# Regrouping the PE work of the indexer dots, the q/k head norms and the sampled-key logits

A Trainium2 kernel in raw Bass, reviewed for correctness before it was run.

## The reference

~~~python
import math
import jax, jax.numpy as jnp
from jax import lax
import numpy as np
D_MODEL = 2048
BATCH = 1
SEQ = 256
DEPTH = 2
DEC_BATCH = 8
DEC_SEQ = 1
PAST_LEN = 2048
PAGE_SIZE = 128
SSM_W = 1024
SSM_GROUP = 16
SSM_GROUPS = SSM_W // SSM_GROUP
SSM_P = 64
DT_MIN = 0.001
DT_MAX = 0.1
N_HEADS = 8
N_KV_HEADS = 4
HEAD_DIM = 128
GQA_GROUP = N_HEADS // N_KV_HEADS
ATT_W = N_HEADS * HEAD_DIM
KV_W = N_KV_HEADS * HEAD_DIM
N_IDX_HEADS = 16
IDX_DIM = 64
IDX_SCALE = (IDX_DIM * N_IDX_HEADS) ** -0.5
TOPK_MAX = 256
Q_BLOCK = 128
ROPE_THETA = 10000.0
N_BRANCH = 2
BR_W = SSM_W
IN_SIZES = (SSM_W, ATT_W, KV_W, KV_W, N_IDX_HEADS * IDX_DIM, IDX_DIM, N_IDX_HEADS)
IN_COLS = SSM_W + ATT_W + 2 * KV_W + N_IDX_HEADS * IDX_DIM + IDX_DIM + N_IDX_HEADS + N_BRANCH * D_MODEL
D_FF = -(-8 * D_MODEL // (3 * 256)) * 256
EPS = 1e-6
kernel_name = "hybrid_s5_dsa_gated_decoder_step"
def rmsnorm(x, g):
    xf = x.astype(jnp.float32)
    y = xf * lax.rsqrt(jnp.mean(xf * xf, axis=-1, keepdims=True) + EPS)
    return (y * g.astype(jnp.float32)).astype(x.dtype)
def rope(x, pos):
    half = x.shape[-1] // 2
    freqs = ROPE_THETA ** (-jnp.arange(half, dtype=jnp.float32) / half)
    ang = pos.astype(jnp.float32)[:, None] * freqs[None, :]
    cos = jnp.cos(ang)[None, :, None, :]
    sin = jnp.sin(ang)[None, :, None, :]
    xf = x.astype(jnp.float32)
    x1, x2 = xf[..., :half], xf[..., half:]
    return jnp.concatenate([x1 * cos - x2 * sin, x2 * cos + x1 * sin], axis=-1).astype(x.dtype)
def s5_discretize(a_re, a_im, log_dt, b_re, b_im):
    dt = jnp.exp(log_dt.astype(jnp.float32))[:, None]
    lr, li = a_re.astype(jnp.float32), a_im.astype(jnp.float32)
    mag = jnp.exp(lr * dt)
    ab_re, ab_im = mag * jnp.cos(li * dt), mag * jnp.sin(li * dt)
    zr, zi = ab_re - 1.0, ab_im
    den = lr * lr + li * li
    fr = (zr * lr + zi * li) / den
    fi = (zi * lr - zr * li) / den
    br, bi = b_re.astype(jnp.float32), b_im.astype(jnp.float32)
    bb_re = fr[..., None] * br - fi[..., None] * bi
    bb_im = fr[..., None] * bi + fi[..., None] * br
    return ab_re, ab_im, bb_re, bb_im
def s5_combine(e1, e2):
    a1r, a1i, b1r, b1i = e1
    a2r, a2i, b2r, b2i = e2
    return (a2r * a1r - a2i * a1i, a2r * a1i + a2i * a1r,
            a2r * b1r - a2i * b1i + b2r, a2r * b1i + a2i * b1r + b2i)
def s5_scan(u, h0_re, h0_im, a_re, a_im, log_dt, b_re, b_im, c_re, c_im, d):
    nb, s = u.shape[0], u.shape[1]
    uf = u.astype(jnp.float32).reshape(nb, s, SSM_GROUPS, SSM_GROUP)
    ab_re, ab_im, bb_re, bb_im = s5_discretize(a_re, a_im, log_dt, b_re, b_im)
    bu_re = jnp.einsum('bsgw,gpw->bsgp', uf, bb_re)
    bu_im = jnp.einsum('bsgw,gpw->bsgp', uf, bb_im)
    h0r, h0i = h0_re.astype(jnp.float32), h0_im.astype(jnp.float32)
    bu_re = bu_re.at[:, 0].add(ab_re * h0r - ab_im * h0i)
    bu_im = bu_im.at[:, 0].add(ab_re * h0i + ab_im * h0r)
    aa_re = jnp.broadcast_to(ab_re, bu_re.shape)
    aa_im = jnp.broadcast_to(ab_im, bu_im.shape)
    _, _, h_re, h_im = lax.associative_scan(s5_combine, (aa_re, aa_im, bu_re, bu_im), axis=1)
    y = (jnp.einsum('bsgp,gwp->bsgw', h_re, c_re.astype(jnp.float32))
         - jnp.einsum('bsgp,gwp->bsgw', h_im, c_im.astype(jnp.float32)))
    y = y.reshape(nb, s, SSM_W) + d.astype(jnp.float32) * u.astype(jnp.float32)
    return y.astype(u.dtype), h_re[:, -1], h_im[:, -1]
def sparse_attend(q, q_idx, w_idx, q_pos, k_idx_all, gather_kv):
    nb, t = q.shape[0], q.shape[1]
    n_keys = k_idx_all.shape[1]
    topk = min(TOPK_MAX, n_keys // 4)
    dots = jnp.einsum('bthd,bsd->bths', q_idx.astype(jnp.float32), k_idx_all.astype(jnp.float32))
    score = jnp.einsum('bth,bths->bts', w_idx.astype(jnp.float32), jax.nn.relu(dots)) * IDX_SCALE
    admissible = jnp.arange(n_keys)[None, :] <= q_pos[:, None]
    score = jnp.where(admissible[None], score, -jnp.inf)
    top_val, top_idx = lax.top_k(score, topk)
    valid = jnp.isfinite(top_val)
    k_sel, v_sel = gather_kv(top_idx)
    qg = q.reshape(nb, t, N_KV_HEADS, GQA_GROUP, HEAD_DIM).astype(jnp.float32)
    logits = jnp.einsum('btkgd,btnkd->btkgn', qg, k_sel.astype(jnp.float32)) * (HEAD_DIM ** -0.5)
    logits = jnp.where(valid[:, :, None, None, :], logits, -jnp.inf)
    p = jax.nn.softmax(logits, axis=-1)
    o = jnp.einsum('btkgn,btnkd->btkgd', p, v_sel.astype(jnp.float32))
    return o.reshape(nb, t, ATT_W).astype(q.dtype)
def attend_prompt(q, k, v, q_idx, k_idx, w_idx, pos):
    nb, s = q.shape[0], q.shape[1]
    n_blocks = s // Q_BLOCK
    bidx = jnp.arange(nb)[:, None, None]
    def gather(idx):
        return k[bidx, idx], v[bidx, idx]
    def to_blocks(a):
        return jnp.moveaxis(a.reshape((nb, n_blocks, Q_BLOCK) + a.shape[2:]), 1, 0)
    def one_block(args):
        qb, qib, wb, pb = args
        return sparse_attend(qb, qib, wb, pb, k_idx, gather)
    out = lax.map(one_block, (to_blocks(q), to_blocks(q_idx), to_blocks(w_idx), pos.reshape(n_blocks, Q_BLOCK)))
    return jnp.moveaxis(out, 0, 1).reshape(nb, s, ATT_W)
def make_sample_attend(cache_k_l, cache_v_l, cache_kidx_l, page_table):
    def attend(q, k_new, v_new, q_idx, k_idx_new, w_idx, pos):
        nb, t = q.shape[0], q.shape[1]
        past = page_table.shape[1] * PAGE_SIZE
        kidx_past = cache_kidx_l[page_table].reshape(nb, past, IDX_DIM)
        k_idx_all = jnp.concatenate([kidx_past.astype(k_idx_new.dtype), k_idx_new], axis=1)
        bidx = jnp.arange(nb)[:, None, None]
        def gather(idx):
            in_past = (idx < past)[..., None, None]
            pidx = jnp.minimum(idx, past - 1)
            phys = page_table[bidx, pidx // PAGE_SIZE]
            off = pidx % PAGE_SIZE
            nidx = jnp.clip(idx - past, 0, t - 1)
            ks = jnp.where(in_past, cache_k_l[phys, off].astype(k_new.dtype), k_new[bidx, nidx])
            vs = jnp.where(in_past, cache_v_l[phys, off].astype(v_new.dtype), v_new[bidx, nidx])
            return ks, vs
        return sparse_attend(q, q_idx, w_idx, pos, k_idx_all, gather)
    return attend
def trunk_layer(x, pos, h0_re, h0_im, attend, norm_mix, w_in, q_norm, k_norm,
                a_re, a_im, log_dt, b_re, b_im, c_re, c_im, d, w_glu, w_branch, w_out,
                norm_ffn, w_ffn_up, w_ffn_down):
    nb, s = x.shape[0], x.shape[1]
    xn = rmsnorm(x, norm_mix)
    proj = xn @ w_in
    u, q, k, v, qi, ki, wi, gl = jnp.split(proj, np.cumsum(IN_SIZES).tolist(), axis=-1)
    q = rope(rmsnorm(q.reshape(nb, s, N_HEADS, HEAD_DIM), q_norm), pos)
    k = rope(rmsnorm(k.reshape(nb, s, N_KV_HEADS, HEAD_DIM), k_norm), pos)
    v = v.reshape(nb, s, N_KV_HEADS, HEAD_DIM)
    qi = rope(qi.reshape(nb, s, N_IDX_HEADS, IDX_DIM), pos)
    ki = rope(ki.reshape(nb, s, 1, IDX_DIM), pos)[:, :, 0]
    y_att = attend(q, k, v, qi, ki, wi, pos)
    y_ssm, h_re, h_im = s5_scan(u, h0_re, h0_im, a_re, a_im, log_dt, b_re, b_im, c_re, c_im, d)
    y_ssm = jax.nn.gelu(y_ssm)
    y_ssm = y_ssm * jax.nn.sigmoid(y_ssm @ w_glu)
    gates = jax.nn.sigmoid(gl.astype(jnp.float32)).reshape(nb, s, N_BRANCH, D_MODEL)
    merged = gates[:, :, 0] * (y_ssm @ w_branch[0]) + gates[:, :, 1] * (y_att @ w_branch[1])
    x = x + merged.astype(x.dtype) @ w_out
    hn = rmsnorm(x, norm_ffn)
    gate, up = jnp.split(hn @ w_ffn_up, 2, axis=-1)
    x = x + (jax.nn.silu(gate) * up) @ w_ffn_down
    return x, k, v, ki, h_re, h_im
def setup_inputs(seed: int = 0) -> dict:
    key = jax.random.key(seed)
    ks = jax.random.split(key, 32)
    n_pages = PAST_LEN // PAGE_SIZE
    n_used = DEC_BATCH * n_pages
    n_pool = n_used + max(1, n_used // 4)
    f32 = jnp.float32
    def nrm(k, shape, scale=1.0):
        return jax.random.normal(k, shape, f32) * scale
    page_table = jax.random.permutation(ks[7], n_pool)[:n_used].reshape(DEC_BATCH, n_pages).astype(jnp.int32)
    a_im_base = math.pi * jnp.arange(SSM_P, dtype=f32)
    return {
        "x_prompt": nrm(ks[0], (BATCH, SEQ, D_MODEL)),
        "x_sample": nrm(ks[1], (DEC_BATCH, DEC_SEQ, D_MODEL)),
        "cache_k": nrm(ks[2], (DEPTH, n_pool, PAGE_SIZE, N_KV_HEADS, HEAD_DIM)),
        "cache_v": nrm(ks[3], (DEPTH, n_pool, PAGE_SIZE, N_KV_HEADS, HEAD_DIM)),
        "cache_kidx": nrm(ks[4], (DEPTH, n_pool, PAGE_SIZE, IDX_DIM)),
        "state_ssm_re": nrm(ks[5], (DEPTH, DEC_BATCH, SSM_GROUPS, SSM_P), 0.1),
        "state_ssm_im": nrm(ks[6], (DEPTH, DEC_BATCH, SSM_GROUPS, SSM_P), 0.1),
        "page_table": page_table,
        "norm_mix": 1.0 + nrm(ks[8], (DEPTH, D_MODEL), 0.02),
        "w_in": nrm(ks[9], (DEPTH, D_MODEL, IN_COLS), D_MODEL ** -0.5),
        "q_norm": 1.0 + nrm(ks[10], (DEPTH, HEAD_DIM), 0.02),
        "k_norm": 1.0 + nrm(ks[11], (DEPTH, HEAD_DIM), 0.02),
        "ssm_a_re": -0.5 + nrm(ks[12], (DEPTH, SSM_GROUPS, SSM_P), 0.01),
        "ssm_a_im": a_im_base + nrm(ks[13], (DEPTH, SSM_GROUPS, SSM_P), 0.01),
        "ssm_log_dt": jax.random.uniform(ks[14], (DEPTH, SSM_GROUPS), f32, math.log(DT_MIN), math.log(DT_MAX)),
        "ssm_b_re": nrm(ks[15], (DEPTH, SSM_GROUPS, SSM_P, SSM_GROUP), (2 * SSM_GROUP) ** -0.5),
        "ssm_b_im": nrm(ks[16], (DEPTH, SSM_GROUPS, SSM_P, SSM_GROUP), (2 * SSM_GROUP) ** -0.5),
        "ssm_c_re": nrm(ks[17], (DEPTH, SSM_GROUPS, SSM_GROUP, SSM_P), SSM_P ** -0.5),
        "ssm_c_im": nrm(ks[18], (DEPTH, SSM_GROUPS, SSM_GROUP, SSM_P), SSM_P ** -0.5),
        "ssm_d": nrm(ks[19], (DEPTH, SSM_W)),
        "w_glu": nrm(ks[20], (DEPTH, SSM_W, SSM_W), SSM_W ** -0.5),
        "w_branch": nrm(ks[21], (DEPTH, N_BRANCH, BR_W, D_MODEL), BR_W ** -0.5),
        "w_out": nrm(ks[22], (DEPTH, D_MODEL, D_MODEL), D_MODEL ** -0.5),
        "norm_ffn": 1.0 + nrm(ks[23], (DEPTH, D_MODEL), 0.02),
        "w_ffn_up": nrm(ks[24], (DEPTH, D_MODEL, 2 * D_FF), D_MODEL ** -0.5),
        "w_ffn_down": nrm(ks[25], (DEPTH, D_FF, D_MODEL), D_FF ** -0.5),
    }
def reference(x_prompt, x_sample, cache_k, cache_v, cache_kidx, state_ssm_re, state_ssm_im, page_table,
              norm_mix, w_in, q_norm, k_norm, ssm_a_re, ssm_a_im, ssm_log_dt, ssm_b_re, ssm_b_im,
              ssm_c_re, ssm_c_im, ssm_d, w_glu, w_branch, w_out, norm_ffn, w_ffn_up, w_ffn_down):
    nb = x_prompt.shape[0]
    pos_p = jnp.arange(x_prompt.shape[1], dtype=jnp.int32)
    pos_s = PAST_LEN + jnp.arange(x_sample.shape[1], dtype=jnp.int32)
    h_zero = jnp.zeros((nb, SSM_GROUPS, SSM_P), jnp.float32)
    xp, xs = x_prompt, x_sample
    kp_l, vp_l, kip_l, hrp_l, hip_l = [], [], [], [], []
    ks_l, vs_l, kis_l, hrs_l, his_l = [], [], [], [], []
    for l in range(DEPTH):
        lp = (norm_mix[l], w_in[l], q_norm[l], k_norm[l], ssm_a_re[l], ssm_a_im[l], ssm_log_dt[l],
              ssm_b_re[l], ssm_b_im[l], ssm_c_re[l], ssm_c_im[l], ssm_d[l], w_glu[l], w_branch[l],
              w_out[l], norm_ffn[l], w_ffn_up[l], w_ffn_down[l])
        xp, kp, vp, kip, hrp, hip = trunk_layer(xp, pos_p, h_zero, h_zero, attend_prompt, *lp)
        attend_s = make_sample_attend(cache_k[l], cache_v[l], cache_kidx[l], page_table)
        xs, kss, vss, kis, hrs, his = trunk_layer(xs, pos_s, state_ssm_re[l], state_ssm_im[l], attend_s, *lp)
        kp_l.append(kp); vp_l.append(vp); kip_l.append(kip); hrp_l.append(hrp); hip_l.append(hip)
        ks_l.append(kss); vs_l.append(vss); kis_l.append(kis); hrs_l.append(hrs); his_l.append(his)
    return (xp, xs,
            jnp.stack(kp_l), jnp.stack(vp_l), jnp.stack(kip_l), jnp.stack(hrp_l), jnp.stack(hip_l),
            jnp.stack(ks_l), jnp.stack(vs_l), jnp.stack(kis_l), jnp.stack(hrs_l), jnp.stack(his_l))
_drawn_inputs = setup_inputs
def setup_inputs(seed=0):
    import zlib
    import numpy as np
    out = dict(_drawn_inputs(seed))
    spreads = {}
    factors = {'q_norm': 8.0, 'k_norm': 2.804, 'ssm_a_re': 4.375}
    for name, (base, spread) in spreads.items():
        noise = np.random.default_rng([zlib.crc32(name.encode()), seed]).standard_normal(out[name].shape)
        drawn = base * np.exp(spread * noise) if base else spread * noise
        out[name] = __import__('jax').numpy.asarray(drawn.astype(out[name].dtype))
    for name, factor in factors.items():
        out[name] = (out[name] * factor).astype(out[name].dtype)
    return out
~~~

## The kernel before

This version passed the check below.

Parts that the change does not touch are left out, as marked.

~~~python
from contextlib import ExitStack
import concourse.bass as bass
from concourse import mybir
F32 = mybir.dt.float32
F32R = mybir.dt.float32r
I32 = mybir.dt.int32
U32 = mybir.dt.uint32
ACT = mybir.ActivationFunctionType
ALU = mybir.AluOpType
AX = mybir.AxisListType
P = 128
DEPTH = 2
DM = 2048
SEQ = 256
NS = 8
T = SEQ + NS
TP = 320
PAST = 2048
PAGE = 128
NPAGES = PAST // PAGE
POOL = 160
NH, NKV, HD = 8, 4, 128
NIH, ID = 16, 64
DFF = 5632
TOPK_S = 256
TOPK_P = 64
NHK = NH + NKV
NT = DM // P
FF = DFF // P
ST = 32
HALF = ST // 2
CH = 16
NC = SEQ // CH
EPS = 1e-6
IDX_SCALE = float((ID * NIH) ** -0.5)
ATT_SCALE = float(HD ** -0.5)
NEG = -3.0e38
BIG = 1.0e30
QI, KI, U, K, Q, V, GL = 1, 9, 10, 18, 22, 30, 34
NPROJ = 34
NIN = 66
SEQ_GLU, SEQ_BR, SEQ_OUT, SEQ_UP = 66, 74, 106, 122
UN_GLU, UN_BR, UN_OUT, UN_FFN = 132, 140, 172, 204
G_GLU, G_BR0, G_BR1, G_OUT, G_END = 132, 140, 156, 172, 204
LATE = {92: 0, 93: 1, 94: 0, 95: 1, 96: 2, 97: 3, 98: 0, 99: 2, 100: 3, 101: 0, 102: 2, 103: 3, 104: 0, 105: 2}
BESIDE = {59: 2, 60: 0, 63: 1, 65: 2, 66: 0, 69: 1, 71: 2, 72: 0, 75: 1, 77: 2, 78: 0, 81: 1, 83: 2, 84: 0, 87: 2}
ADDED = [60, 63, 66, 69, 72, 75, 78, 81, 84, 87]
SPLIT = [*range(10, 56), 59, 65, 71, 77, 83, *LATE, *range(G_GLU, G_END)]
X_AT = 112
TURN_AT = (140, 142, 144, 146, 148, 149, 150, 151)
KT8 = 8 * P
KT11 = 11 * P
HF = FF // 2
UPU, DNU = 4 * HF, 2 * NT
PHASES = ((True, UPU, KT8, 0, 0, SEQ_UP), (False, DNU, KT11, 0, UPU, SEQ_UP + 2 * HF),
          (True, UPU, KT8, 1, UPU + DNU, SEQ_UP + 2 * HF + NT), (False, DNU, KT11, 1, 2 * UPU + DNU, SEQ_UP + 4 * HF + NT))
AHEAD = 3
NCONST = 4 * P + 4 * T + P + NS + P + NS + 2 * P + NS + 2 + TOPK_S + 2
# ... lines 59 to 90 left out
def build(nc, d, o):
    with ExitStack() as ctx:
        def sb(name, shape, dt=F32):
            return ctx.enter_context(nc.sbuf_tensor(name, shape, dt))
# ... lines 95 to 102 left out
        def sb(name, shape, dt=F32):
            return early.enter_context(nc.sbuf_tensor(name, shape, dt))
# ... lines 105 to 135 left out
        def inp(name, shape, dt=F32R):
            return inner.enter_context(nc.sbuf_tensor(name, shape, dt))
# ... lines 138 to 149 left out
        def mid(name, shape, dt=F32R):
            return middle.enter_context(nc.sbuf_tensor(name, shape, dt))
# ... lines 152 to 176 left out
        def late(name, shape, dt=F32R):
            return ctx.enter_context(nc.sbuf_tensor(name, shape, dt))
# ... lines 179 to 238 left out
        NK = P + 1
# ... lines 240 to 247 left out
        new_in = cut[0:NS, 10:11]
        sel_col = cut[:, 12:15]
        new_prob, new_prob_t = powers[:, 776:784], powers[0:NS, 784:784 + P]
        pp = proj[:, V:V + 4, :].rearrange("p a t -> p (a t)")
        prob = pp[:, 0:512].rearrange("p (b n) -> p b n", b=2)
        probt = pp[:, 512:1024].rearrange("p (b n) -> p b n", b=2)
        xg = arena[:, 48 * T:64 * T].rearrange("p (k t) -> p k t", t=T)
        sum_sq = rs[:, 1, :]
        sq = tmp[:, 0:2 * T].rearrange("p (b t) -> p b t", b=2)
        th = tmp[:, 2 * T:4 * T].rearrange("p (b t) -> p b t", b=2)
        new_keys = cc[0:NS, 0, 0:16, :].rearrange("p s n -> p (s n)")
        new_values = rs[0:NS].rearrange("p b t -> p (b t)")[:, 0:NKV * HD]
        sprobs = tmp[:, 0:TOPK_S + 1]
        rows_out = tmp[:, 384:512]
        pw = tmp[:, 0:1024]
        one_hot = rs[:, 1, 0:2 * NHK]
        def steps_first(a):
            return a.rearrange("p (j c) -> p j c", j=CH)
        def by_step(a):
            return a.rearrange("p (c j) -> p j c", j=CH)
        def chunks_first(a):
            return a.rearrange("p (c j) -> p c j", j=CH)
        def by_chunk(a):
            return a.rearrange("p (j c) -> p c j", j=CH)
        HIGH_AT = (0, KT8, 8 * T, 8 * T + KT8)
        late_high = (whb[:, :, 0:KT8 // 2], whv[:], *(
            whq[:, KT8 * j:KT8 * j + KT8].rearrange("p (c n) -> p c n", c=2) for j in range(2)))
        def unit_w(u):
            if u in LATE:
                raw, low = (a[:, u % 6, :].rearrange("p (c n) -> p c n", c=2) for a in (ring, wlow))
                return raw, late_high[LATE[u]], low
            if BESIDE.get(u) == 2:
                raw, low = (a[:, u % 6, :].rearrange("p (c n) -> p c n", c=2) for a in (ring, wlow))
                return raw, late_high[0], low
            at = HIGH_AT[2 + BESIDE[u] if u in BESIDE else u % 4]
            return ring[:, u % 6, :], (wih if u < G_GLU else wmh)[:, at:at + KT8], wlow[:, u % 6, :]
        def weight(a, u, k):
            return a[:, k // 4, k % 4 * P:k % 4 * P + P] if u in LATE or BESIDE.get(u) == 2 else a[:, k * P:(k + 1) * P]
        def high_free(u):
            if u in LATE:
                return max((n + 1 for n in LATE if n < u and LATE[n] == LATE[u]), default=ADDED[-1] + 1)
            if u in BESIDE:
                return max((n + 1 for n in BESIDE if n < u and BESIDE[n] == BESIDE[u]), default=56)
            if u < 14:
                return 0
            if G_GLU <= u < G_GLU + 4:
                return G_GLU - 1 if u < G_GLU + 2 else G_GLU
            return u - 3
        def highs_by(u):
            return sum(n <= u for n in SPLIT)
        def lows_by(u):
            return sum(n <= u for n in SPLIT)
        main = [ctx.enter_context(nc.psum_tensor(f"main{i}", [P, 512], F32)) for i in range(4)]
        side = [ctx.enter_context(nc.psum_tensor(f"side{i}", [P, 512], F32)) for i in range(4)]
        consts_in = ctx.enter_context(nc.semaphore("consts_in"))
        consts_rest = ctx.enter_context(nc.semaphore("consts_rest"))
        gn_in = ctx.enter_context(nc.semaphore("gn_in"))
        u_in = [ctx.enter_context(nc.semaphore(f"unit_weights_in{i}")) for i in range(6)]
        kidx_in = [ctx.enter_context(nc.semaphore(f"kidx_in{i}")) for i in range(2)]
        kg_in = [ctx.enter_context(nc.semaphore(f"kg_in{i}")) for i in range(NS)]
        vg_in = [ctx.enter_context(nc.semaphore(f"vg_in{i}")) for i in range(NS)]
        low_added = [ctx.enter_context(nc.semaphore(f"low_added{i}")) for i in range(2)]
        cleared = []
        def sem(name):
            s = ctx.enter_context(nc.semaphore(name))
            cleared.append(s.num)
            return s
        x_out = ctx.enter_context(nc.semaphore("x_out"))
# ... lines 316 to 428 left out
        for layer in range(DEPTH):
            with nc.Block() as block:
# ... lines 431 to 438 left out
                def _(sp):
# ... lines 440 to 462 left out
                    sp.wait_ge(iroped, 9)
                    sp.dma_start(o["kidx"][layer], proj[0:ID, KI, :]).then_inc(stored, 16)
                    sp.wait_ge(qroped, 12)
                    sp.dma_start(o["k"][layer], proj[:, K:K + 4, 0:SEQ]).then_inc(stored, 16)
# ... lines 467 to 501 left out
                def _(pe):
# ... lines 503 to 532 left out
                    def w_in_blocks(first, count):
                        for f in range(first, first + count):
                            for c in range(2):
                                w_in_unit(f, c)
                    def w_in_piece(f, k0, n):
                        c = k0 // 8
                        unit_part(2 * f + c, f, c, xn, xh, xl, k0 % 8, n, c == 0, c == 1)
# ... lines 540 to 564 left out
                    for t in range(9):
# ... lines 566 to 568 left out
                        if t >= 2:
                            pe.wait_ge(irot_used, t - 1)
                        mm(side[2 + t % 2][:, 0:T], rot64, proj[:, QI + t, :], start=True, stop=True).then_inc(irot_ready, 1)
                        if t % 2 == 1:
                            w_in_piece(U + 4, t // 2 * 4, 4)
                    pe.wait_ge(proj_copied, 10)
                    pe.wait_ge(s5_copied, 3)
                    for b in range(2):
                        nc.tensor.transpose(side[0][:, b * NIH:(b + 1) * NIH], proj[ID:ID + NIH, KI, b * P:(b + 1) * P], ident[ID:ID + NIH, ID:ID + NIH])
                    mm(side[0][:, 32:40], spread, proj[ID:ID + NIH, KI, SEQ:T], start=True, stop=True).then_inc(wt_ready, 1)
                    w_in_blocks(U + 5, 3)
                    pe.wait_ge(qb_ready, 1)
# ... lines 581 to 594 left out
                            pe.wait_ge(wq_copied, 2)
                        pe.wait_ge(dots_relu, c + 1)
                        for q in range(4 if c < 4 else 1):
                            page = 4 * c + q if c < 4 else NPAGES - 1
                            at = P - NS - NS * page
                            out = side[3][:, 0:P] if c < 4 else side[3][:, P:NK]
                            m = mm(out, wide_ws[:, at:at + P], rdots[:, c % 2, q * P:(q + 1) * P] if c < 4 else rdots[:, 0, 0:1],
                                   start=c == 4 or page == 0, stop=c == 4 or page == NPAGES - 1)
                        m.then_inc(sc_ready, 1)
                    sample_dots(0)
                    sample_dots(1)
                    sample_scores(0)
                    sample_scores(1)
                    for u in range(2 * NIH):
                        b, h = divmod(u, NIH)
                        r = ID * (h % 2)
                        if u >= 2 and u % 2 == 0:
                            pe.wait_ge(pi_relu, u)
                        mm(side[u % 2][:, 0:(b + 1) * P], proj[r:r + ID, QI + h // 2, b * P:(b + 1) * P],
                           proj[r:r + ID, 0 if r else KI, 0:(b + 1) * P], start=True, stop=True).then_inc(pi_dots, 1)
                        if u % 2 == 1:
                            w_in_piece(K + u // 8, u // 2 % 4 * 4, 4)
                    pe.wait_ge(pi_relu, 32)
                    w_in_blocks(K + 4, 4)
                    sample_dots(2)
                    for c in range(3, 5):
                        sample_dots(c)
                        sample_scores(c - 1)
                    sample_scores(4)
                    def s5_in(half, block, share):
                        for v in range(2 * HALF):
                            c, q = v // 4 % 2, v % 4
                            f, r = 4 * half + v // 8, 32 * q
                            if v >= 4 and q == 0:
                                pe.wait_ge(bu_copied, 32 * half + v)
                            mm(side[q][:, 0:T], bbt[r:r + 32, c, f, :], proj[r:r + 32, U + f, :],
                               start=True, stop=True).then_inc(bu_ready, 1)
# ... lines 632 to 637 left out
                    def s5_out(half):
                        pe.wait_ge(scan_done, half + 1)
                        for fl in range(4):
# ... lines 641 to 646 left out
                            m.then_inc(y_ready, 1)
                    pe.wait_ge(pi_relu, 32)
                    pe.wait_ge(sc_copied, 1)
                    pe.wait_ge(proj_copied, 18)
# ... lines 651 to 670 left out
                    fill(1)
                    pe.wait_ge(pick_step, 3)
                    def spread_rows(h):
                        for g in range(3):
                            n = min(3, NS - 3 * g)
                            if h == 1:
                                pe.wait_ge(spread_used, g + 1)
                            mm(side[1 + g][:, 0:n * (NK + 1)], rank_of[:, h * P:(h + 1) * P],
                               per_seq[:, 3 * g:3 * g + n, :].rearrange("p b n -> p (b n)"), start=True, stop=True).then_inc(spread_ready, 1)
                        fill(1)
                    def sum_heads(first, last):
                        for t in range(first, last + 1):
                            if t == 0:
                                pe.wait_ge(one_hot_made, 1)
                            pe.wait_ge(qsq_ready, t + 1)
                            mm(side[0][0:NHK, 0:T], one_hot[:, NHK - 1 - t:2 * NHK - 1 - t], sq[:, t % 2, :],
                               start=t == 0, stop=t == NHK - 1).then_inc(qsum_ready, 1)
                    spread_rows(0)
                    sum_heads(0, 5)
                    spread_rows(1)
                    sum_heads(6, 8)
                    fill(1)
                    sum_heads(9, NHK - 1)
                    fill(2)
                    pe.wait_ge(spread_used, 6)
                    for t in range(NHK):
                        if t == 0:
                            pe.wait_ge(qinv_ready, 1)
                        if t >= 4:
                            pe.wait_ge(qnormed, t - 3)
                        mm(side[t % 4][:, 0:T], ident[0:NHK, t:t + 1].to_broadcast([NHK, P]), rs[0:NHK, 0, :],
                           start=True, stop=True).then_inc(qinv_spread, 1)
                        if t in (5, NHK - 1):
                            fill(1)
                    pe.wait_ge(qnormed, NHK)
                    pe.wait_ge(cneg, 1)
                    s5_out(0)
                    pe.wait_ge(y_added, 4)
                    s5_in(1, 50, 6)
                    pe.wait_ge(bu_copied, 64)
                    pe.wait_ge(proj_copied, 34)
                    for b in range(2):
                        for g in range(NKV):
                            m = nc.tensor.transpose(side[2 + b][:, g * HD:(g + 1) * HD], proj[:, V + g, b * P:(b + 1) * P], ident)
                        m.then_inc(vt_ready, 1)
                    w_in_blocks(53, 1)
# ... lines 717 to 774 left out
                    def turn_keys(b):
                        pe.wait_ge(kg_in[b], layer * 32 + 32)
                        for j in range(2):
# ... lines 778 to 784 left out
                            m.then_inc(kt_ready, 1)
                    def sample_logits(b):
                        pe.wait_ge(kt_copied, 2 * b + 2)
                        if b == 0:
                            pe.wait_ge(q_spread, 1)
                            for kv in range(NKV):
                                mm(side[2][32 * kv:32 * kv + 32, 0:TOPK_S + 1], row_seq[:, 32 * kv:32 * kv + 32], hide, start=True, stop=False)
                            for n in range(NS):
                                for kv in range(NKV):
                                    mm(side[2][32 * kv:32 * kv + 16, TOPK_S:TOPK_S + 1], q_own[:, kv, 16 * n:16 * n + 16],
                                       proj[:, K + kv, SEQ + n:SEQ + n + 1], start=False, stop=False)
                        for kv in range(NKV):
                            m = mm(side[2][32 * kv:32 * kv + 16, 0:TOPK_S], q_own[:, kv, 16 * b:16 * b + 16],
                                   ktr[:, b % 2, TOPK_S * kv:TOPK_S * (kv + 1)], start=False, stop=b == NS - 1)
                        m.then_inc(sl_ready, 1)
                    for u in range(G_BR0, G_BR1 - 4):
                        if u in TURN_AT:
                            b = TURN_AT.index(u)
                            turn_keys(b)
                            if b >= 1:
                                sample_logits(b - 1)
                        branch_unit(u)
                    sample_logits(NS - 1)
                    branch_unit(G_BR1 - 4)
                    pe.wait_ge(sprob, 1)
                    for h in range(2):
                        m = nc.tensor.transpose(side[0][:, h * P:(h + 1) * P], sprobs[:, h * P:(h + 1) * P], ident)
                    m.then_inc(spt_ready, 1)
                    pe.wait_ge(sprob, 2)
                    nc.tensor.transpose(side[3][0:NS, 0:P], new_prob, ident).then_inc(spt_ready, 1)
                    branch_unit(G_BR1 - 3)
                    pe.wait_ge(spt_copied, 2)
                    for kv in range(NKV):
                        mm(side[1][32 * kv:32 * kv + 32, 0:HD], new_prob_t[:, 32 * kv:32 * kv + 32], new_values[:, kv * HD:(kv + 1) * HD],
                           start=True, stop=False)
                    for b in range(NS):
                        pe.wait_ge(vg_in[b], layer * 32 + 32)
                        for h in range(2):
# ... lines 823 to 827 left out
                    pe.wait_ge(so_rows, 1)
                    nc.tensor.transpose(side[3][:, P:2 * P], rows_out, ident).then_inc(so_turned, 1)
                    branch_unit(G_BR1 - 1)
                    pe.wait_ge(at_low_ready, 1)
# ... lines 832 to 874 left out
                def _(act):
# ... lines 876 to 879 left out
                    def highs_to(last):
                        nonlocal next_high
                        while next_high <= last:
# ... lines 883 to 890 left out
                            if u in ADDED:
                                af(high, raw, ACT.Copy)
                                af(low, raw, ACT.Copy, scale=-1.0).then_inc(less_high, 1)
                            else:
                                af(high, raw, ACT.Copy).then_inc(unit_high, 1)
# ... lines 896 to 911 left out
                    def evac_gates(first, count):
                        for f in range(first, first + count):
                            highs_to(min(2 * f + 5, ADDED[-1]))
                            act.wait_ge(units, 2 * f + 2)
                            af(gates[:, (f - GL + 16) % 32, :], main[f % 4][:, 0:T], ACT.Tanh, scale=0.5).then_inc(bank_free[f % 4], 1)
                    def load_root():
                        af(small[:, 6:7], small[:, 7:8], ACT.Sqrt)
                    act.wait_ge(sq_used, 1)
                    af(rs[:, 0, :], side[3][:, 0:T], ACT.Sqrt, bias=small[:, 7:8], scale=1.0 / DM).then_inc(std_ready, 1)
                    if layer:
                        act.wait_ge(x_out, 64 * layer)
# ... lines 923 to 944 left out
                    act.wait_ge(wt_ready, 1)
                    af(wq[:].rearrange("p b h -> p (b h)"), side[0][:, 0:32], ACT.Copy, scale=IDX_SCALE).then_inc(wq_copied, 1)
                    act.wait_ge(ws_ready, 1)
                    act.sem_inc(wq_copied, 1)
                    evac_u(U + 4, 4)
                    def sample_index(c):
                        n = 512 if c < 4 else 1
                        act.wait_ge(dots_ready, c + 1)
                        if c >= 2:
                            act.wait_ge(sc_ready, c - 1)
                        af(rdots[:, c % 2, 0:n], side[1 + c % 2][:, 0:n], ACT.Relu).then_inc(dots_relu, 1)
                    sample_index(0)
                    sample_index(1)
                    for u in range(2 * NIH):
                        n = (u // NIH + 1) * P
                        act.wait_ge(pi_dots, u + 1)
                        if u >= 2:
                            act.wait_ge(pi_acc, u - 1)
                        af(irel[:, u % 2, 0:n], side[u % 2][:, 0:n], ACT.Relu).then_inc(pi_relu, 1)
                        if u % 4 == 0:
                            highs_to(39 + u // 4)
                        if u % 8 == 1 and u > 8:
                            evac_one(K + u // 8 - 1, 0)
                    evac_one(K + 3)
                    act.drain().then_inc(proj_copied, 4)
                    evac_proj(K + 4, 4)
                    for c in range(2, 5):
                        sample_index(c)
                    act.wait_ge(sc_ready, 5)
                    af(score, side[3][:, 0:NK], ACT.Copy, scale=IDX_SCALE).then_inc(sc_copied, 1)
                    def coefficients(half):
                        tiles = slice(HALF * half, HALF * half + HALF)
                        for near in (True, False):
                            table = step_coef[half] if near else far_coef[:]
                            for kind in range(2):
                                power = apow[:, kind, :, tiles] if near else far_pow[:, :, kind, tiles]
                                for c in range(2):
                                    af(table[:, :, kind, c:ST:2], power, ACT.Copy, scale=-1.0 if kind and c else 1.0).then_inc(s5_copied, 1)
                    def bu(half):
                        for v in range(2 * HALF):
# ... lines 985 to 1003 left out
                    for t in range(NHK):
                        if t >= 2:
                            act.wait_ge(qsum_ready, t - 1)
                        if t < 1:
                            act.wait_ge(proj_copied, 34)
                        af(sq[:, t % 2, :], proj[:, K + t, :], ACT.Square).then_inc(qsq_ready, 1)
                        if t == 1:
                            highs_to(94)
                        if t == 5:
                            evac_gates(46, 1)
                            highs_to(95)
                        if t == 10:
                            act.wait_ge(gix_ready, 1)
                            highs_to(96)
                        if t == 11:
                            highs_to(97)
                            evac_gates(47, 1)
                    load_root()
                    act.wait_ge(qsum_ready, NHK)
                    af(rs[0:NHK, 0, :], side[0][0:NHK, 0:T], ACT.Sqrt, bias=small[0:NHK, 7:8], scale=1.0 / HD).then_inc(qstd_ready, 1)
                    highs_to(98)
                    highs_to(99)
                    evac_gates(48, 1)
                    highs_to(100)
                    evac_gates(49, 1)
                    highs_to(101)
                    act.wait_ge(y_ready, 4)
                    highs_to(102)
                    bu(1)
                    for b in range(2):
                        act.wait_ge(vt_ready, b + 1)
                        af(vnat[:, b, :], side[2 + b][:, :], ACT.Copy).then_inc(v_copied, 1)
                    act.wait_ge(units, 106)
                    coefficients(1)
                    evac_gates(50, 4)
# ... lines 1039 to 1047 left out
                    for u in range(2 * NH + 2):
                        if u < 2 * NH:
# ... lines 1050 to 1053 left out
                            af(prob[:, u % 2, 0:n], prob[:, u % 2, 0:n], ACT.Exp, bias=small[:, u % 2:u % 2 + 1], scale=-1.0,
                               accum_out=small[:, 2 + u % 2:3 + u % 2]).then_inc(pa_exp, 1)
                        if 1 <= u <= 2 * NH:
                            w = u - 1
# ... lines 1058 to 1073 left out
                    def gelu(half):
                        for f in range(4 * half, 4 * half + 4):
                            act.wait_ge(y_added, f + 1)
                            af(chunks_first(proj[:, QI + f, 0:SEQ]), by_chunk(proj[:, U + f, 0:SEQ]), ACT.Gelu_apprx_tanh)
                            af(proj[:, QI + f, SEQ:T], proj[:, U + f, SEQ:T], ACT.Gelu_apprx_tanh).then_inc(gelu_done, 1)
                    gelu(0)
                    gelu(1)
                    act.wait_ge(y_ready, 8)
                    act.wait_ge(gelu_done, 8)
                    for half in range(2):
                        f = slice(4 * half, 4 * half + 4)
                        af(yh[:, f, :], proj[:, QI + 4 * half:QI + 4 * half + 4, :], ACT.Copy).then_inc(y_high_ready, 1)
                    highs_to(G_GLU + 1)
                    evac_gates(65, 1)
                    highs_to(G_GLU + 2)
                    for m in range(8):
                        highs_to(G_GLU + m + 3)
                        act.wait_ge(units, UN_GLU + m + 1)
                        if m >= 2:
                            act.wait_ge(glu_done, m - 1)
                        af(th[:, m % 2, :], main[(SEQ_GLU + m) % 4][:, 0:T], ACT.Tanh, scale=0.5).then_inc(glu_tanh, 1)
                        act.wait_ge(glu_tanh, m + 1)
                        act.sem_inc(bank_free[(SEQ_GLU + m) % 4], 1)
                        act.wait_ge(glu_done, m + 1)
                        af(glh[:, m, :], proj[:, QI + m, :], ACT.Copy).then_inc(glu_high_ready, 1)
                    act.wait_ge(kvn_out, 32)
                    for u in range(G_BR0, G_BR1 - 4):
# ... lines 1101 to 1109 left out
                    af(sprobs, side[2][:, 0:TOPK_S + 1], ACT.Exp, bias=small[:, 4:5], scale=ATT_SCALE,
                       accum_out=small[:, 5:6]).then_inc(sexp, 1)
                    highs_to(G_BR1 - 1)
                    act.wait_ge(pa_oc, 2 * NH)
# ... lines 1114 to 1124 left out
                    def finish(i, s, up, half, n0, seq0):
                        if not up and half == 1 and s % 2 == 1 and layer < DEPTH - 1:
# ... lines 1127 to 1129 left out
                            act.wait_ge(resid, 2 * NT + k + 1)
                            af(sum_sq if k == 0 else sq[:, k % 2, :], x[:, k, :], ACT.Square).then_inc(sq_ready, 1)
                        if not up or s % 4 != 1:
                            return
# ... lines 1134 to 1143 left out
                    for k in range(NT):
# ... lines 1145 to 1148 left out
                        if k == 0:
                            act.wait_ge(xn_ready, NT)
                        af(sum_sq if k == 0 else sq[:, k % 2, :], x[:, k, :], ACT.Square).then_inc(sq_ready, 1)
                    high(0, 2, KT8)
                    act.wait_ge(sq_used, 2)
                    act.wait_ge(xn_ready, NT)
                    af(rs[:, 0, :], side[3][:, 0:T], ACT.Sqrt, bias=small[:, 7:8], scale=1.0 / DM).then_inc(std_ready, 1)
                    ffn_steps(act, high, finish, load_root if layer < DEPTH - 1 else None)
                @block.vector
                def _(dve):
# ... lines 1159 to 1177 left out
                    for k in range(NT):
                        tt(xn[:, k, :], xg[:, k, :], rs[:, 0, :], ALU.mult).then_inc(xn_ready, 1)
                    for k in range(NT):
                        split_low(k)
# ... lines 1182 to 1188 left out
                    D = [disc[:, j, :] for j in range(20)]
                    tt(D[2], lr, D[0], ALU.mult).then_inc(angle_ready, 1)
                    st.link(tt(D[7], li, D[0], ALU.mult))
                    MAGIC = 12582912.0
                    TWO_PI = 6.283185307179586
                    C1, C2 = 6.28125, TWO_PI - 6.28125
                    LIM = 3.1415925
# ... lines 1196 to 1275 left out
                    dve.wait_ge(iroped, 9)
                    v.tensor_copy(proj[ID:P, 0, :], proj[0:ID, KI, :]).then_inc(iroped, 1)
                    lows_to(31)
                    dve.wait_ge(wt_ready, 1)
# ... lines 1280 to 1291 left out
                    for u in range(2 * NIH):
                        b, h = divmod(u, NIH)
                        n, at = (b + 1) * P, b * P
                        dve.wait_ge(pi_relu, u + 1)
                        if u == 0:
                            dve.wait_ge(wq_copied, 1)
                        acc = iacc[:, at:at + n]
                        if h == 0:
                            tsc(acc, irel[:, u % 2, 0:n], wq[:, b, h:h + 1], None, ALU.mult).then_inc(pi_acc, 1)
                        else:
                            dve.wait_ge(pi_acc, u)
                            stt(acc, irel[:, u % 2, 0:n], wq[:, b, h:h + 1], acc, ALU.mult, ALU.add).then_inc(pi_acc, 1)
                        if u % 4 == 2:
                            lows_to(39 + u // 4)
                    for b in range(2):
# ... lines 1307 to 1317 left out
                        st.link(tt(bias[:, at:at + n], acc, work, ALU.is_equal))
                        tsc(bias[:, at:at + n], bias[:, at:at + n], -BIG, None, ALU.mult).then_inc(pi_done, 1)
                    def count_at(values, bound):
                        tsc(counted, values, bound, 0.0, ALU.is_ge, ALU.add, accum_out=n_over_r[:, 0:1]).then_inc(count_ready, 1)
# ... lines 1322 to 1341 left out
                    def pick():
# ... lines 1343 to 1351 left out
                        st.link(tt(above, above, equal, ALU.add))
                        v.tensor_tensor_scan(prefix, ones[:, 0:1].to_broadcast([P, NK]), above, 0.0, ALU.mult, ALU.add).then_inc(pick_step, 1)
                        dve.wait_ge(pick_step, 2)
                        lows_to(92)
# ... lines 1356 to 1417 left out
                            stt(proj[:, U + f, :], proj[:, U + f, :], dsk[:, f:f + 1], side[f % 4][:, 0:T], ALU.mult, ALU.add)\
                                .then_inc(y_added, 1)
                    lows_to(53)
                    dve.wait_ge(sc_copied, 1)
                    st.link(tsc(score[:, P:NK], score[:, P:NK], new_keep, new_pad, ALU.mult, ALU.add))
                    lows_to(55)
                    dve.wait_ge(bu_copied, 32)
                    count_at(score, 0.0)
                    scan(0, bisect)
                    dve.wait_ge(hs_saved, 1)
                    dve.sem_inc(scan_done, 1)
                    st.link(v.memset(one_hot, 0.0))
                    v.memset(one_hot[:, NHK - 1:NHK], 1.0).then_inc(one_hot_made, 1)
                    pick()
                    dve.wait_ge(qstd_ready, 1)
                    v.reciprocal(rs[0:NHK, 0, :], rs[0:NHK, 0, :]).then_inc(qinv_ready, 1)
                    lows_to(98)
                    for t in range(12):
                        if t == 6:
                            lows_to(99)
                        dve.wait_ge(qinv_spread, t + 1)
                        g = gqk[:, 0:1] if t >= 4 else gqk[:, 1:2]
                        stt(proj[:, K + t, :], proj[:, K + t, :], g, side[t % 4][:, 0:T], ALU.mult, ALU.mult).then_inc(qnormed, 1)
                    lows_to(100)
                    skip(0)
                    lows_to(101)
                    dve.wait_ge(qnormed, NHK)
                    for t in range(12):
                        tile, buf = proj[:, K + t, :], th[:, t % 2, :]
                        if t >= 2:
                            dve.wait_ge(qroped, t - 1)
# ... lines 1449 to 1454 left out
                    def masked(u):
# ... lines 1456 to 1460 left out
                        v.tensor_tensor_reduce(prob[:, u % 2, 0:n], side[u % 2][:, 0:n], bias[:, at:at + n], -ATT_SCALE, -NEG,
                                               ALU.add, ALU.min, small[:, u % 2:u % 2 + 1]).then_inc(pa_masked, 1)
                    def normed(u):
                        dve.wait_ge(pa_exp, u + 1)
                        s = small[:, 2 + u % 2:3 + u % 2]
                        v.reciprocal(s, s).then_inc(pa_inv, 1)
                    def attend(n):
                        u = n // 2
# ... lines 1469 to 1487 left out
                    for m in range(8):
                        lows_to(G_GLU + m + 3)
                        dve.wait_ge(glu_tanh, m + 1)
                        stt(proj[:, QI + m, :], th[:, m % 2, :], 1.0, proj[:, QI + m, :], ALU.add, ALU.mult).then_inc(glu_done, 1)
                        dve.wait_ge(glu_high_ready, m + 1)
                        tt(gll[:, m, :], proj[:, QI + m, :], glh[:, m, :].bitcast(F32), ALU.subtract).then_inc(glu_low_ready, 1)
                    def merge_low(m):
                        dve.wait_ge(sum_high, m + 1)
# ... lines 1496 to 1527 left out
                    st.link(v.tensor_reduce(small[:, 6:7], side[2][:, 0:TOPK_S + 1], AX.X, ALU.max))
                    tsc(small[:, 4:5], small[:, 6:7], -ATT_SCALE, None, ALU.mult).then_inc(smax_ready, 1)
                    dve.wait_ge(sexp, 1)
                    st.link(v.reciprocal(small[:, 6:7], small[:, 5:6]))
                    tsc(sprobs, sprobs, small[:, 6:7], None, ALU.mult).then_inc(sprob, 1)
                    dve.wait_ge(sprob, 1)
                    tsc(new_prob, seq_row, sprobs[:, TOPK_S:TOPK_S + 1], None, ALU.mult).then_inc(sprob, 1)
# ... lines 1535 to 1566 left out
                    def add_square(k):
                        dve.wait_ge(sq_ready, k + 1)
                        if k >= 2:
                            dve.wait_ge(sq_added, k - 1)
                        tt(sum_sq, sum_sq, sq[:, k % 2, :], ALU.add).then_inc(sq_added, 1)
                    for k in range(NT):
                        lows_to(min(G_OUT + 2 * k + 4, G_END - 1))
# ... lines 1574 to 1586 left out
                    def finish(i, s, up, half, n0, seq0):
                        if up and s % 4 == 1:
                            j, pair = s // 4, HF * half + s // 4
                            bank = (seq0 + 2 * j) % 4
                            dve.wait_ge(units, i * 8 + (UN_FFN + n0 + s + 1))
                            tt(th[:, j, :].unsqueeze(1), main[bank][:, 0:T].unsqueeze(1), rs[:, 0:1, :], ALU.mult).then_inc(gate_scaled, 1)
                            dve.wait_ge(gate_scaled, i * 2 + (pair + 1))
                            dve.sem_inc(bank_free[bank], 1)
# ... lines 1595 to 1702 left out
def rope_tables(np, half, copies):
# ... lines 1704 to 1713 left out
    return np.tile(cos, (2 * copies, 1)), np.tile(sin, (2 * copies, 1)), rot
def kernel(**inputs):
# ... lines 1716 to 1751 left out
    spread[ID:ID + NIH] = np.tile(np.eye(NIH, dtype=f32), (1, NS))
# ... lines 1753 to 1764 left out
    consts = np.concatenate([np.eye(P, dtype=f32), np.ones((P, P), f32), rot128, rot64, cosq, sinq, cosi, sini, spread, own,
                             row_seq, seq_row, same_seq, before_seq, is_seq, new_key, np.tile(pick, (P, 1)), rank], axis=1)
# ... lines 1767 to 1781 left out
    for name, a in arrays.items():
        a = np.ascontiguousarray(a)
        feeds["in_" + name] = a
        d[name] = nc.dram_tensor("in_" + name, a.shape, mybir.dt.from_np(a.dtype), kind="ExternalInput").ap()
    def out(name, shape):
        return nc.dram_tensor("out_" + name, shape, F32, kind="ExternalOutput").ap()
# ... lines 1788 to 1803 left out
~~~

## The change

The change makes the tensor engine switch less often between small and full-array matmuls. Indexer dots for the prompt are issued in rows of eight (first query block) or four (second), packed side by side in `side[0]` and `side[1]`. The projection pieces that used to alternate with the dots follow each row as a batch. The q/k norm sums and their spread use all 128 rows through a wider `one_hot` and the full `ident`, and the sampled logits run two sequences at a time.

~~~diff
--- before.py
+++ after.py
@@ -259,9 +259,9 @@
         new_values = rs[0:NS].rearrange("p b t -> p (b t)")[:, 0:NKV * HD]
         sprobs = tmp[:, 0:TOPK_S + 1]
         rows_out = tmp[:, 384:512]
         pw = tmp[:, 0:1024]
-        one_hot = rs[:, 1, 0:2 * NHK]
+        one_hot = rs[:, 1, 0:NHK + P]
         def steps_first(a):
             return a.rearrange("p (j c) -> p j c", j=CH)
         def by_step(a):
             return a.rearrange("p (c j) -> p j c", j=CH)
@@ -282,8 +282,12 @@
             at = HIGH_AT[2 + BESIDE[u] if u in BESIDE else u % 4]
             return ring[:, u % 6, :], (wih if u < G_GLU else wmh)[:, at:at + KT8], wlow[:, u % 6, :]
         def weight(a, u, k):
             return a[:, k // 4, k % 4 * P:k % 4 * P + P] if u in LATE or BESIDE.get(u) == 2 else a[:, k * P:(k + 1) * P]
+        def index_row(u):
+            return 8 >> u // NIH
+        def index_place(u):
+            return u % index_row(u) // 2 * (u // NIH + 1) * P
         def high_free(u):
             if u in LATE:
                 return max((n + 1 for n in LATE if n < u and LATE[n] == LATE[u]), default=ADDED[-1] + 1)
             if u in BESIDE:
@@ -606,15 +610,17 @@
                     sample_scores(0)
                     sample_scores(1)
                     for u in range(2 * NIH):
                         b, h = divmod(u, NIH)
-                        r = ID * (h % 2)
-                        if u >= 2 and u % 2 == 0:
+                        r, row = ID * (h % 2), index_row(u)
+                        at = index_place(u)
+                        if u and u % row == 0:
                             pe.wait_ge(pi_relu, u)
-                        mm(side[u % 2][:, 0:(b + 1) * P], proj[r:r + ID, QI + h // 2, b * P:(b + 1) * P],
+                        mm(side[u % 2][:, at:at + (b + 1) * P], proj[r:r + ID, QI + h // 2, b * P:(b + 1) * P],
                            proj[r:r + ID, 0 if r else KI, 0:(b + 1) * P], start=True, stop=True).then_inc(pi_dots, 1)
-                        if u % 2 == 1:
-                            w_in_piece(K + u // 8, u // 2 % 4 * 4, 4)
+                        if u % row == row - 1:
+                            for j in range((u + 1 - row) // 2, (u + 1) // 2):
+                                w_in_piece(K + j // 4, j % 4 * 4, 4)
                     pe.wait_ge(pi_relu, 32)
                     w_in_blocks(K + 4, 4)
                     sample_dots(2)
                     for c in range(3, 5):
@@ -682,9 +688,9 @@
                         for t in range(first, last + 1):
                             if t == 0:
                                 pe.wait_ge(one_hot_made, 1)
                             pe.wait_ge(qsq_ready, t + 1)
-                            mm(side[0][0:NHK, 0:T], one_hot[:, NHK - 1 - t:2 * NHK - 1 - t], sq[:, t % 2, :],
+                            mm(side[0][:, 0:T], one_hot[:, NHK - 1 - t:NHK - 1 - t + P], sq[:, t % 2, :],
                                start=t == 0, stop=t == NHK - 1).then_inc(qsum_ready, 1)
                     spread_rows(0)
                     sum_heads(0, 5)
                     spread_rows(1)
@@ -697,9 +703,9 @@
                         if t == 0:
                             pe.wait_ge(qinv_ready, 1)
                         if t >= 4:
                             pe.wait_ge(qnormed, t - 3)
-                        mm(side[t % 4][:, 0:T], ident[0:NHK, t:t + 1].to_broadcast([NHK, P]), rs[0:NHK, 0, :],
+                        mm(side[t % 4][:, 0:T], ident[:, t:t + 1].to_broadcast([P, P]), rs[:, 0, :],
                            start=True, stop=True).then_inc(qinv_spread, 1)
                         if t in (5, NHK - 1):
                             fill(1)
                     pe.wait_ge(qnormed, NHK)
@@ -800,11 +806,13 @@
                     for u in range(G_BR0, G_BR1 - 4):
                         if u in TURN_AT:
                             b = TURN_AT.index(u)
                             turn_keys(b)
-                            if b >= 1:
+                            if b and b % 2 == 0:
+                                sample_logits(b - 2)
                                 sample_logits(b - 1)
                         branch_unit(u)
+                    sample_logits(NS - 2)
                     sample_logits(NS - 1)
                     branch_unit(G_BR1 - 4)
                     pe.wait_ge(sprob, 1)
                     for h in range(2):
@@ -959,9 +967,9 @@
                         n = (u // NIH + 1) * P
                         act.wait_ge(pi_dots, u + 1)
                         if u >= 2:
                             act.wait_ge(pi_acc, u - 1)
-                        af(irel[:, u % 2, 0:n], side[u % 2][:, 0:n], ACT.Relu).then_inc(pi_relu, 1)
+                        af(irel[:, u % 2, 0:n], side[u % 2][:, index_place(u):index_place(u) + n], ACT.Relu).then_inc(pi_relu, 1)
                         if u % 4 == 0:
                             highs_to(39 + u // 4)
                         if u % 8 == 1 and u > 8:
                             evac_one(K + u // 8 - 1, 0)
@@ -1019,9 +1027,9 @@
                             highs_to(97)
                             evac_gates(47, 1)
                     load_root()
                     act.wait_ge(qsum_ready, NHK)
-                    af(rs[0:NHK, 0, :], side[0][0:NHK, 0:T], ACT.Sqrt, bias=small[0:NHK, 7:8], scale=1.0 / HD).then_inc(qstd_ready, 1)
+                    af(rs[:, 0, :], side[0][:, 0:T], ACT.Sqrt, bias=small[:, 7:8], scale=1.0 / HD).then_inc(qstd_ready, 1)
                     highs_to(98)
                     highs_to(99)
                     evac_gates(48, 1)
                     highs_to(100)
@@ -1429,9 +1437,9 @@
                     st.link(v.memset(one_hot, 0.0))
                     v.memset(one_hot[:, NHK - 1:NHK], 1.0).then_inc(one_hot_made, 1)
                     pick()
                     dve.wait_ge(qstd_ready, 1)
-                    v.reciprocal(rs[0:NHK, 0, :], rs[0:NHK, 0, :]).then_inc(qinv_ready, 1)
+                    v.reciprocal(rs[:, 0, :], rs[:, 0, :]).then_inc(qinv_ready, 1)
                     lows_to(98)
                     for t in range(12):
                         if t == 6:
                             lows_to(99)
~~~

## The check

The check is the build for the chip, then a run in the instruction-level simulator with its race detector on. The run must end, and the outputs must be finite and agree with the reference within bounds. The ways it can end:

A. it passes
B. a data race: two accesses to the same memory (SBUF, PSUM or DRAM) that nothing orders, a PSUM bank conflict among them
C. a semaphore race: a wait that different increments can meet, or an increment or clear that is not ordered with a wait and can change what the wait sees
D. deadlock or hang: instructions wait on each other for ever, whether the build finds the cycle, the simulator stops, or the run times out
E. NaN or inf turns up in an output or on the way
F. wrong values: finite, but they differ from the reference by more than the check allows
G. a read of memory that was never written or still holds another tile's data, or an access out of bounds
H. the build refuses the kernel: no space, an operand or instruction that the hardware rules do not allow, or a check of the builder such as low-precision accumulation
I. the chip stops the program with an error

## The review, before the run

**Indexer dots in `side[0]` and `side[1]` (least trusted).**
- PE writes `side[u % 2][:, at:at + (b + 1) * P]`. ACT reads the same columns after `act.wait_ge(pi_dots, u + 1)`, which the diff leaves as it was.
- The column arithmetic is right. For b=0 the row is 8 and the places are 0, 128, 256, 384. For b=1 the row is 4 and the places are 0 and 256. Both end at 512.
- Reuse of columns is ordered: `if u and u % row == 0: pe.wait_ge(pi_relu, u)` drains a whole row first.
- Inside a row nothing holds PE back. Dot 0 lands in `side[0][:, 0:128]` and raises `pi_dots` to 1, so ACT may start its Relu. PE goes on with dot 1 in `side[1]` and dot 2 in `side[0][:, 128:256]`. No wait puts dot 2 after ACT's read of dot 0.
- That is a PE write and an ACT read of one bank, on the same partitions, unordered. Disjoint columns do not help: the Trainium skill's PSUM page makes bank × quadrant the unit and says collisions are not arbitrated. Dot 2 also carries `start=True`, which acts on the whole bank's written-bits.
- The same holds for dots 4 and 6 against reads 0, 2 and 4, for the odd dots in `side[1]`, and for the second dot per bank in b=1 rows.
- The old code waited for `pi_relu >= u` at every even u. Each bank then held one dot, and PE never wrote a bank with a read outstanding.
- An overlap in time is also likely. The row issues back to back, while each Relu is a separate ACT instruction throttled by `pi_acc`.
- ACT would have to wait for the row's last dot, or PE would need one bank per dot in flight.

**Sampled logits against `ktr[:, b % 2]`.**
- `turn_keys(2)` now precedes `sample_logits(0)`, so PE order no longer protects buffer 0 from the copy for b=2. The copier needs its own wait of the form `sl_ready >= b - 1`. That code is left out, so this is a second possible race.
- With such a wait and a PSUM bank per `j`, there is no cycle. `turn_keys(2)` needs only the b=1 copies. `sample_logits(0)` and `(1)` need `kt_copied` 2 and 4, and the b=2 copy then sees `sl_ready` 1. If both `j` shared one bank, it would deadlock.
- All eight calls still happen: pairs at b=2, 4 and 6, then `NS - 2` and `NS - 1`. `start` at b=0 and `stop` at b=7 remain in order.

**Projection pieces.**
- j runs 0–3, 4–7, 8–9, 10–11, 12–13, 14–15, so each piece is issued once.
- ACT at u=4 calls `highs_to(40)`, which needs 37 finished units. PE gives that after dot 7 without waiting on ACT beyond `highs_to(39)` at u=0 and DVE's `lows_to(39)` at u=2.
- At u=12, unit 42 needs unit 38, which needs only highs and lows up to 39.
- `evac_one` at u=9, 17 and 25 finds K, K+1 and K+2 finished. No hang here.

**Head norms.**
- `one_hot` is 140 wide. The slice for t starts at 11−t, so its one sits at column t, and the slice that reaches furthest, at t = 0, is 11:139.
- Rows 12–127 of `side[0]` become exact zeros. Sqrt gives about 1e-3 through EPS and the reciprocal about 1000, so all of `rs[:, 0, :]` is written and finite. `ident[:, t:t+1]` multiplies the extra rows by zero.
- `side[0]` stays one open group; `spread_rows` uses `side[1]` to `side[3]`. ACT reads only after `qsum_ready` 12, and PE reuses the bank after `qinv_ready`.
- The wider `rs` spans overlap the same earlier `sum_sq` and norm accesses as before, so the same waits cover them.

**Rest.** Shapes, dtypes and the K=64 row groups are unchanged. Neighbouring dots in different row groups still go to different banks.

Chances: A 0.20, B 0.63, C 0.02, D 0.06, E 0.01, F 0.03, G 0.02, H 0.02, I 0.01.

Forecast: B

## The result

The version failed with a data race.

~~~text
PsumBankConflict: PSUM bank conflict (core 0): Activation READ(side0) and the earlier PE WRITE(side0) both use PSUM bank 4, partitions 0-31, and nothing orders them: the earlier instruction is PE instruction #740 and engine Activation is only synchronized with PE instructions through #734. Two engines may not access one 2048-byte PSUM bank within the same 32-partition quadrant at the same time, reads included and whether or not their bytes overlap (here partitions 0-127 on PE and 0-127 on Activation): the bank is one single-ported RAM per partition and the hardware does not arbitrate. On trn2 the NEFF runs to completion and NRT reports TRAINIUM_NC_ERROR_TYPE_PSUM_COLLISION (NRT_EXEC_COMPLETED_WITH_ERR, code 1004), a colliding read can return corrupted data and a colliding Activation or DVE write is mostly dropped; measured for every pairing of a PE write, an Activation read or write and a DVE read or write in one block, clean across quadrants and across banks. Order the two with a semaphore wait, or put them on different banks. (neuron-cc's scheduler fences such pairs, in a pass concourse does not run; Tile serializes the accesses to each PSUM bank.)
Prior Instruction I-1683 :  PE Matmult out=[dt.float32@side0_set+384:[[512, 128], [1, 128]]] in=[dt.float32@proj_set+2376:[[8976, 64], [1, 128]], dt.float32@proj_set+1056:[[8976, 64], [1, 128]]] start_tensor_calc=True stop_tensor_calc=True tile_size=(64, 128) tile_position=(0, 0)  update:S[pi_dots]++1
Current Instruction I-8095 : ACT Activation wait:S[pi_dots]>=1 out=[dt.float32@arena_set+14336:[[16896, 128], [1, 128]]] in=[dt.float32@side0_set:[[512, 128], [1, 128]], 0, 1, 0] func=ActivationFunctionType.Relu  update:S[pi_relu]++1
~~~

## The repair

A later version passed the same check. Against the failing version:

~~~diff
--- before.py
+++ after.py
@@ -959,19 +959,19 @@
                         n = 512 if c < 4 else 1
                         act.wait_ge(dots_ready, c + 1)
                         if c >= 2:
                             act.wait_ge(sc_ready, c - 1)
                         af(rdots[:, c % 2, 0:n], side[1 + c % 2][:, 0:n], ACT.Relu).then_inc(dots_relu, 1)
                     sample_index(0)
                     sample_index(1)
                     for u in range(2 * NIH):
                         n = (u // NIH + 1) * P
-                        act.wait_ge(pi_dots, u + 1)
+                        act.wait_ge(pi_dots, u - u % index_row(u) + index_row(u))
                         if u >= 2:
                             act.wait_ge(pi_acc, u - 1)
                         af(irel[:, u % 2, 0:n], side[u % 2][:, index_place(u):index_place(u) + n], ACT.Relu).then_inc(pi_relu, 1)
                         if u % 4 == 0:
                             highs_to(39 + u // 4)
                         if u % 8 == 1 and u > 8:
                             evac_one(K + u // 8 - 1, 0)
                     evac_one(K + 3)
                     act.drain().then_inc(proj_copied, 4)
~~~

## Why

The fault lies between two loops over the same dots, one of which the change regrouped.

On PE, the wait is now `if u and u % row == 0:` / `pe.wait_ge(pi_relu, u)`, of which the condition is new, and the destination is `side[u % 2][:, at:at + (b + 1) * P]`. For the first query block `index_row(u)` is 8. PE therefore issues dots 0 to 7 with no wait between them: the even ones into `side[0]` at columns 0, 128, 256 and 384, the odd ones into `side[1]` at the same places.

On ACT, the trip for dot u still starts with `act.wait_ge(pi_dots, u + 1)`. That wait orders the Relu after its own dot and the dots before it. It does not order the Relu against later dots of the row that go to the same bank.

The message fits this count. ACT waits on `S[pi_dots]>=1` and reads from column 0 of `side0`, so this is the trip u = 0. ACT is synchronized with PE through #734, which is then dot 0.

The earlier write is #740, at `side0_set+384` and 128 columns wide. In the first row u = 6 and u = 7 have `index_place(u)` equal to 384, u = 7 goes to `side[1]`, and #740 is six instructions after #734. So the write is dot 6 and the read is Relu 0.

The columns are disjoint. The rule goes by bank and 32-partition quadrant, and both instructions cover partitions 0-127 of bank 4.

The version before had one dot per bank and waited for `pi_relu` to reach u at every even u from 2 on. No write could then enter a bank with a read outstanding.

The repair changes one line, to `act.wait_ge(pi_dots, u - u % index_row(u) + index_row(u))`.
- For u = 0 to 7 the value is 8, and for 8 to 15 it is 16.
- In the second block, with rows of four, it is 20, 24, 28 and 32.

ACT now reads nothing of a row until the row's last dot is done. The wait on `pi_relu` at the next row's start, already there, keeps PE out until every Relu of the row is done. Each bank passes whole from PE to ACT and back, so this cures the fault.

It adds no cycle, because PE waits on nothing between the first and last dot of a row.

The repair shows no other hunk, and the repaired version passed. The batched projection pieces, the full-height head norms and the paired `sample_logits` calls therefore stand as changed and have no part in the failure.

The evidence does not settle why the checker named dot 6 rather than dot 2 or 4, which no wait orders against the same read either. `side[1]` and the rows of the second block have the same missing order, but a single report is printed, so no message shows them.

## On a chip

Yes, where the two overlap in time. The Trainium skill's PSUM page says the hardware does not arbitrate a TensorE write against a ScalarE read of one bank and quadrant: the run ends with status 1004 and the read can return wrong data, even at disjoint columns. No chip run of this kernel is shown, so how often dots 2, 4 and 6 would meet a Relu is open.

## The review in hindsight

The review was right in letter and place. The deciding step was to set the row-level wait on PE against the per-dot wait on ACT and to ask what holds dot 2 back: "No wait puts dot 2 after ACT's read of dot 0." It then judged the pair by bank and quadrant instead of by columns, and listed dots 4 and 6 as well; the tool named dot 6. The first remedy it offered, that ACT wait for the row's last dot, is the repair.

Its remark that `start=True` "acts on the whole bank's written-bits" carries no harm here. Only bits are cleared, not data, and each dot is complete in one matmul, so no partial sum is lost.

The second suspicion, `ktr` under the paired `sample_logits`, was properly left as dependent on code left out. The repaired version passed without touching it.

## What to carry to other kernels

When several results are packed into one PSUM bank that used to hold one, recheck both directions of the handover: the reader must be ordered after every write into the same bank and quadrant that is not itself held behind the read, and the next writer after the last read. Disjoint columns do not make a PE write and an ACT or DVE read independent, because the unit is bank and 32-partition quadrant. If a change coarsens the wait on one engine from each item to a group, look at the wait on the other engine: one that still counts single items can leave the rest of the group unordered.
